# A change to a kernel

A Trainium2 kernel in Tile for eight cores. Each change is traced through the code before it is run; then its result is given, and at the end why.

## The inputs

From the reference program:

~~~python
D_MODEL = 1024
BATCH = 1
SEQ = 256
DEPTH = 2
N_MIXERS = 2
SB_HEADS = 16
SB_HEAD_DIM = D_MODEL // SB_HEADS
Q_BLOCK = 128
D_RNN = (D_MODEL * 5) // 4
LRU_BLOCKS = 10
LRU_BLOCK_W = D_RNN // LRU_BLOCKS
CONV_W = 4
LRU_C = 8.0
D_FF = ((8 * D_MODEL // 3 + 127) // 128) * 128
N_SUB = 3
MACARON_W = 0.5
EPS = 1e-6
N_SB_LAYERS = (DEPTH + 1) // 2
N_LRU_LAYERS = DEPTH // 2
kernel_name = "hybrid_stickbreak_rglru_macaron_adaln"
_drawn_inputs = setup_float32
def setup_float32(seed: int = 0) -> dict:
    key = jax.random.key(0)
    ks = jax.random.split(key, 24)
    D = D_MODEL
    f32 = jnp.float32
    nrm = lambda k, shape, s: jax.random.normal(k, shape, f32) * s
    x = nrm(ks[0], (BATCH, SEQ, D), 1.0)
    c = nrm(ks[1], (BATCH, D), 1.0)
    mod_w = nrm(ks[2], (DEPTH, D, N_SUB * 3 * D), 0.2 * D ** -0.5)
    mod_b = nrm(ks[3], (DEPTH, N_SUB * 3 * D), 0.05)
    norm_g = 1.0 + nrm(ks[4], (DEPTH, N_SUB, D), 0.02)
    ffn_w_gu = nrm(ks[5], (DEPTH, 2, D, 2 * D_FF), D ** -0.5)
    ffn_w_down = nrm(ks[6], (DEPTH, 2, D_FF, D), D_FF ** -0.5)
    sb_w_qkv = nrm(ks[7], (N_SB_LAYERS, D, 3 * D), D ** -0.5)
    sb_w_o = nrm(ks[8], (N_SB_LAYERS, D, D), D ** -0.5)
    lru_w_in = nrm(ks[9], (N_LRU_LAYERS, D, 2 * D_RNN), D ** -0.5)
    lru_conv_w = nrm(ks[10], (N_LRU_LAYERS, CONV_W, D_RNN), CONV_W ** -0.5)
    lru_conv_b = nrm(ks[11], (N_LRU_LAYERS, D_RNN), 0.02)
    lru_w_r = nrm(ks[12], (N_LRU_LAYERS, LRU_BLOCKS, LRU_BLOCK_W, LRU_BLOCK_W), LRU_BLOCK_W ** -0.5)
    lru_b_r = nrm(ks[13], (N_LRU_LAYERS, D_RNN), 0.1)
    lru_w_i = nrm(ks[14], (N_LRU_LAYERS, LRU_BLOCKS, LRU_BLOCK_W, LRU_BLOCK_W), LRU_BLOCK_W ** -0.5)
    lru_b_i = nrm(ks[15], (N_LRU_LAYERS, D_RNN), 0.1)
    a_c = jax.random.uniform(ks[16], (N_LRU_LAYERS, D_RNN), f32, 0.9, 0.999)
    a0 = a_c ** (1.0 / LRU_C)
    lru_lambda = jnp.log(a0) - jnp.log1p(-a0)
    lru_w_out = nrm(ks[17], (N_LRU_LAYERS, D_RNN, D), D_RNN ** -0.5)
    final_norm_g = 1.0 + nrm(ks[18], (D,), 0.02)
    return {"x": x, "c": c, "mod_w": mod_w, "mod_b": mod_b, "norm_g": norm_g,
            "ffn_w_gu": ffn_w_gu, "ffn_w_down": ffn_w_down,
            "sb_w_qkv": sb_w_qkv, "sb_w_o": sb_w_o,
            "lru_w_in": lru_w_in, "lru_conv_w": lru_conv_w, "lru_conv_b": lru_conv_b,
            "lru_w_r": lru_w_r, "lru_b_r": lru_b_r, "lru_w_i": lru_w_i, "lru_b_i": lru_b_i,
            "lru_lambda": lru_lambda, "lru_w_out": lru_w_out, "final_norm_g": final_norm_g}
def setup_float32(seed=0):
    import zlib
    import numpy as np
    out = dict(_drawn_inputs(seed))
    spreads = {}
    factors = {'lru_b_r': 8.0, 'lru_b_i': 3.405, 'final_norm_g': 2.909}
    for name, (base, spread) in spreads.items():
        noise = np.random.default_rng([zlib.crc32(name.encode()), seed]).standard_normal(out[name].shape)
        drawn = base * np.exp(spread * noise) if base else spread * noise
        out[name] = __import__('jax').numpy.asarray(drawn.astype(out[name].dtype))
    for name, factor in factors.items():
        out[name] = (out[name] * factor).astype(out[name].dtype)
    return out
def setup_inputs():
    return {k: jnp.asarray(v).astype(jnp.bfloat16) for k, v in setup_float32(0).items()}
~~~

## The kernel

This version passes the check below. Parts that the changes do not touch are left out, as marked.

~~~python
import numpy as np
import ml_dtypes
import concourse.bass as bass
from concourse import mybir
F32 = mybir.dt.float32
BF16 = mybir.dt.bfloat16
I32 = mybir.dt.int32
ACT = mybir.ActivationFunctionType
ALU = mybir.AluOpType
EN = mybir.EngineType
DEPTH = 4
SEED = 0.677
CF = (0.5, 1.0, 0.5, 0.25, 1.0, 0.25)
D = 1024
DFF = 2816
FS = 352
DRNN = 1280
EPS = 1e-6
SHARD8 = ("core_a", "core_b", "hbm")
def input_shard_spec():
    return {
        "ffn_w_down": (None, None, SHARD8, None),
        "sb_w_o": (None, SHARD8, None),
    }
def kernel(tc, ins, outs):
# ... lines 26 to 28 left out
    MTS = [(0, 128), (128, 128), (256, 96)]
# ... lines 30 to 42 left out
    own_d = nc.inline_tensor((own * 0.5).astype(np.float32), name="own_tab")
    import contextlib
    st = contextlib.ExitStack()
    with st:
        const = st.enter_context(tc.sbuf_pool(name="const", bufs=1))
# ... lines 48 to 50 left out
        work = st.enter_context(tc.sbuf_pool(name="work", bufs=2))
        ps = st.enter_context(tc.psum_pool(name="psgu", bufs=4))
        psy = st.enter_context(tc.psum_pool(name="psy", bufs=2))
        pss = st.enter_context(tc.psum_pool(name="pss", bufs=2))
        st.enter_context(tc.manual_schedule(engines={EN.PE, EN.Activation, EN.DVE, EN.Pool, EN.SP}))
        mbuf = [xp.tile([128, 8, 3], F32, name=f"mbuf{j}") for j in range(6)]
        hb = [[xp.tile([128, 9 if h == 0 else 8, 8, 16], BF16, name=f"hb{j}_{h}") for h in range(2)] for j in range(6)]
        rb = [[xp.tile([128, 128], F32, name=f"rb{j}_{h}") for h in range(2)] for j in range(6)]
        yb = [[xp.tile([128, D], BF16, name=f"yb{j}_{h}") for h in range(2)] for j in range(6)]
        fb = [xp.tile([128, D], BF16, name=f"fb{h}") for h in range(2)]
        shared = [t[:] for t in mbuf + fb] + [t[:] for g in (hb, rb, yb) for r in g for t in r]
        s1 = const.tile([128, 128], BF16, name="s1")
        s2 = const.tile([128, 128], BF16, name="s2")
        cs = const.tile([8, 128], BF16, name="cs")
        cstt = const.tile([128, 304], BF16, name="cstt")
        xs = const.tile([32, D], BF16, name="xs")
        x2 = ins["x"][0]
        mb = ins["mod_b"].rearrange("l (n p) -> (l n) p", p=128)
        nc.sync.dma_start(out=cs[:], in_=ins["c"].rearrange("o (c p) -> (o c) p", p=128))
        nc.scalar.dma_start(out=cstt[:], in_=cst_d[:])
        pid = nc.sync.partition_id()
        pida = nc.scalar.partition_id()
        b0 = (pid * 5) // 4
        for h in range(2):
            nc.scalar.dma_start(out=xs[16 * h:16 * h + 16, :], in_=x2[bass.ds(pida * 16 + 128 * h, 16), :])
        nc.scalar.dma_start(out=s1[:], in_=mb[0:128, :])
        nc.scalar.dma_start(out=s2[0:16, :], in_=mb[128:144, :])
        nc.scalar.dma_start(out=s2[16:64, :], in_=ins["norm_g"].rearrange("l s (c p) -> (l s c) p", p=128))
        nc.scalar.dma_start(out=s2[64:72, :], in_=ins["final_norm_g"].rearrange("(c p) -> c p", p=128))
        ident = cstt[:, 0:128]
        maskb = cstt[:, 128:256]
        sel = cstt[:, 256:272]
        epsc = cstt[:, 272:304]
        inflight = []
        def wload(dst, src):
            i = nc.sync.dma_start(out=dst, in_=src)
            if len(inflight) >= DEPTH:
                tc.add_manual_dep(i.ins, inflight[-DEPTH].ins.name,
                                  mybir.DependencyInfo(mybir.DependencyClass.Sync, mybir.DependencyReason.DATA), reason="throttle")
            inflight.append(i)
        modw = {}
        def load_mod(j, n=4):
            t = wm.tile([128, 8, 384], BF16, name="modw")
            src = ins["mod_w"][j // 3].rearrange("(kc p) n -> p kc n", p=128)
            k = 8 // n
            for a in range(n):
                wload(t[:, k * a:k * a + k, :], src[:, k * a:k * a + k, bass.ds(pid * 384 + (j % 3) * 3072, 384)])
            modw[j] = t
        wgu, wd = {}, {}
        def load_gu(f):
            t = wp.tile([128, 8, 2, FS], BF16, name=f"wgu{f % 3}")
            src = ins["ffn_w_gu"][f // 2, f % 2].rearrange("(kc p) (two n) -> p kc two n", p=128, two=2)
            for a in range(4):
                for two in range(2):
                    wload(t[:, 2 * a:2 * a + 2, two, :], src[:, 2 * a:2 * a + 2, two, bass.ds(pid * FS, FS)])
            wgu[f] = t
        def load_d(f):
            t = wp.tile([128, 3, D], BF16, name=f"wd{f % 3}")
            src = ins["ffn_w_down"][f // 2, f % 2]
            for k, n in ((0, 128), (1, 128), (2, 96)):
                wload(t[0:n, k, :], src[128 * k:128 * k + n, :])
            wd[f] = t
        load_mod(0, 2)
        load_gu(0)
        load_d(0)
        load_mod(1)
        wqkv = wp.tile([128, 8, 3, 128], BF16, name="wqkv")
        src = ins["sb_w_qkv"][0].rearrange("(kc p) (three n) -> p kc three n", p=128, three=3)
        for t3 in range(3):
            wload(wqkv[:, :, t3, :], src[:, :, t3, bass.ds(pid * 128, 128)])
        wo = wp.tile([128, D], BF16, name="wo")
        wload(wo[:], ins["sb_w_o"][0])
        load_mod(2)
        load_gu(1)
        load_d(1)
        load_mod(3)
        load_gu(2)
        load_d(2)
        load_mod(4)
        for nm, r0 in (("lru_conv_b", 80), ("lru_b_r", 82), ("lru_b_i", 84), ("lru_lambda", 86)):
            wload(s2[r0:r0 + 2, :], ins[nm].rearrange("o (n p) -> (o n) p", p=128)[bass.ds(b0, 2), :])
        cw = ins["lru_conv_w"][0].rearrange("w (n p) -> w n p", p=128)
        for tap in range(4):
            wload(s2[72 + 2 * tap:74 + 2 * tap, :], cw[tap, bass.ds(b0, 2), :])
        ownt = const.tile([128, 2], F32, name="ownt")
        wload(ownt[:], own_d[:][:, bass.ds(b0, 2)])
        win = wp.tile([128, 8, 2, 256], BF16, name="win")
        src = ins["lru_w_in"][0].rearrange("(kc p) (two n) -> p kc two n", p=128, two=2)
        for two in (1, 0):
            for a in range(2):
                wload(win[:, 4 * a:4 * a + 4, two, :], src[:, 4 * a:4 * a + 4, two, bass.ds(b0 * 128, 256)])
        wri = wp.tile([128, 2, 2, 128], BF16, name="wri")
        for a, nm in enumerate(("lru_w_r", "lru_w_i")):
            wload(wri[:, a, :, :], ins[nm][0].rearrange("n k j -> k n j")[:, bass.ds(b0, 2), :])
        wout = wp.tile([128, 2, D], BF16, name="wout")
        src = ins["lru_w_out"][0].rearrange("(n p) d -> p n d", p=128)
        for n in range(2):
            wload(wout[:, n, :], src[:, bass.ds(b0 + n, 1), :].rearrange("p o d -> p (o d)"))
        load_mod(5)
        load_gu(3)
        load_d(3)
        ones = const.tile([128, 128], BF16, name="ones")
        nc.vector.memset(ones[:], 1.0)
        zeros = const.tile([128, 256], F32, name="zeros")
        nc.gpsimd.memset(zeros[:], 0.0)
        kT = const.tile([128, 256], BF16, name="kT")
        vpad = [const.tile([128, 4, 64], BF16, name=f"vpad{h}") for h in range(2)]
        qpad = [const.tile([128, 2, 128], BF16, name=f"qpad{h}") for h in range(2)]
        xbt = const.tile([128, 2, 3 + 256], BF16, name="xbt")
        for j in range(6):
            nc.gpsimd.memset(hb[j][0][:, 8, :, :], 0.0)
        for h in range(2):
            nc.gpsimd.memset(vpad[h][:], 0.0)
            nc.gpsimd.memset(qpad[h][:], 0.0)
        nc.gpsimd.memset(xbt[:, :, 0:3], 0.0)
        Qt = [[const.tile([128, 257], F32, name=f"Q{h}{hd}") for hd in range(2)] for h in range(2)]
        for h in range(2):
            for hd in range(2):
                nc.gpsimd.memset(Qt[h][hd][:, 128 * h + 128:128 * h + 129], 1.0)
        hsc = [const.tile([128, 2, 128], F32, name=f"hsc{h}") for h in range(2)]
        lp = const.tile([128, 16], F32, name="lp")
        diag = const.tile([128, 4, 2, 128], BF16, name="diag")
        cps = pss.tile([128, 8], BF16, name="s")
        nc.tensor.transpose(cps[:], cs[:], ident[0:8, 0:8])
        cT = const.tile([128, 8], BF16, name="cT")
        nc.scalar.activation(cT[:], cps[:], ACT.Silu)
        X = [const.tile([128, 8, 16], F32, name=f"X{h}") for h in range(2)]
        xps = ps.tile([128, 8, 32], BF16, name="gu")
        for c in range(8):
            nc.tensor.transpose(xps[:, c, :], xs[:, 128 * c:128 * c + 128], ident[0:32, 0:32])
        for h in range(2):
            nc.vector.tensor_copy(X[h][:], xps[:, :, 16 * h:16 * h + 16])
        modb = const.tile([128, 144], F32, name="modb")
        p1 = pss.tile([128, 128], BF16, name="s")
        nc.tensor.transpose(p1[:], s1[:], ident)
        nc.vector.tensor_copy(modb[:, 0:128], p1[:])
        p2 = pss.tile([128, 72], BF16, name="s")
        nc.tensor.transpose(p2[:], s2[0:72, :], ident[0:72, 0:72])
        nc.vector.tensor_copy(modb[:, 128:144], p2[:, 0:16])
        ng = const.tile([128, 56], F32, name="ng")
        nc.vector.tensor_scalar(ng[:], p2[:, 16:72], 32.0, None, ALU.mult)
        with tc.collective(replica_groups=groups, shared_outs=shared, sems=48) as cc:
            sems = list(cc.sems)
            V = {}
            XA = {}
            prm = {}
            S = {}
            def bc(ap):
                return ap.unsqueeze(2).to_broadcast([128, 8, 16])
            def mod_mm(j):
                mp = pss.tile([128, 3], F32, name="s")
                t = modw[j]
                for m in range(3):
                    for kc in range(8):
                        nc.tensor.matmul(mp[:, m:m + 1], lhsT=t[:, kc, 128 * m:128 * m + 128],
                                         rhs=cT[:, kc:kc + 1], start=(kc == 0), stop=(kc == 7))
                mine = work.tile([128, 3], F32, name="modmine")
                nc.vector.tensor_copy(mine[:], mp[:])
                inc = cc.remote_dma_broadcast_einops(mbuf[j][:], mine[:], remote_sem=sems[j], repeat="R p f -> S p R f")
                cc.wait_inc(sems[j], inc, acquire=[mbuf[j][:]])
            def mod_fin(j):
                v = const.tile([128, 24], F32, name=f"V{j}")
                nc.vector.tensor_tensor(v[:], mbuf[j][:].rearrange("p r f -> p (r f)"), modb[:, 24 * j:24 * j + 24], op=ALU.add)
                A = const.tile([128, 8], F32, name=f"A{j}")
                nc.vector.scalar_tensor_tensor(A[:], v[:, 8:16], 1.0, ng[:, 8 * j:8 * j + 8], op0=ALU.add, op1=ALU.mult)
                nc.vector.tensor_copy(hb[j][0][:, 8, :, 0], v[:, 0:8])
                G = const.tile([128, 8], F32, name=f"G{j}")
                cf = CF[j]
                nc.vector.tensor_scalar(G[:], v[:, 16:24], 1.0, cf, ALU.add, ALU.mult)
                V[j] = (A[:], G[:])
                if j > 0:
                    GA = const.tile([128, 8], F32, name=f"GA{j}")
                    nc.vector.tensor_tensor(GA[:], V[j - 1][1], A[:], op=ALU.mult)
                    V[j] = (A[:], G[:], GA[:])
            def pre_xa(j, h):
                t = work.tile([128, 8, 16], F32, name="xa")
                nc.vector.tensor_tensor(t[:], X[h][:], bc(V[j][0]), op=ALU.mult)
                XA[j, h] = t
            def hsend(j, h, hs):
                dst = hb[j][h]
                sem = sems[6 + 2 * j + h]
                inc = cc.remote_dma_broadcast_einops(dst[:, 0:8].rearrange("p r c t -> p r (c t)"), hs[:].rearrange("p c t -> p (c t)"),
                                                     remote_sem=sem, repeat="R p f -> S p R f")
                cc.wait_inc(sem, inc, acquire=[dst[:, 0:8]])
            def first_send(h):
                hs = work.tile([128, 8, 16], BF16, name="hs")
                nc.vector.tensor_tensor(hs[:], X[h][:], bc(V[0][0]), op=ALU.mult)
                hsend(0, h, hs)
            def recv(j, h):
                src = yb[j][h]
                sp = pss.tile([128, 8, 16], F32, name="s")
                for c in range(8):
                    nc.tensor.matmul(sp[:, c, :], lhsT=src[:, 128 * c:128 * c + 128], rhs=sel, start=True, stop=True)
                if j < 5:
                    u2 = work.tile([128, 8, 16], F32, name="u2")
                    nc.vector.tensor_tensor(u2[:], sp[:], bc(V[j + 1][2]), op=ALU.mult)
                    hs = work.tile([128, 8, 16], BF16, name="hs")
                    nc.vector.tensor_tensor(hs[:], u2[:], XA[j + 1, h][:], op=ALU.add)
                    hsend(j + 1, h, hs)
                u = work.tile([128, 8, 16], F32, name="u")
                nc.vector.tensor_tensor(u[:], sp[:], bc(V[j][1]), op=ALU.mult)
                nc.vector.tensor_tensor(X[h][:], X[h][:], u[:], op=ALU.add)
            def rsqrt(out, sp, shape):
                k = 2.0 ** -65 * SEED
                r0 = work.tile(shape, F32, name="r0")
                a = work.tile(shape, F32, name="ra")
                p = work.tile(shape, F32, name="rp")
                nc.vector.tensor_scalar(r0[:].bitcast(I32), sp.bitcast(I32), 1, -1, ALU.arith_shift_right, ALU.bitwise_xor)
                nc.vector.scalar_tensor_tensor(a[:], r0[:], -k, r0[:], op0=ALU.mult, op1=ALU.mult)
                nc.vector.scalar_tensor_tensor(a[:], a[:], -k, sp, op0=ALU.mult, op1=ALU.mult)
                nc.vector.tensor_scalar(p[:], a[:], -0.375 * k, 1.25 * k, ALU.mult, ALU.add)
                nc.vector.tensor_tensor(p[:], p[:], a[:], op=ALU.mult)
                nc.vector.scalar_tensor_tensor(out, p[:], -1.875 * k, r0[:], op0=ALU.add, op1=ALU.mult)
            def stat_mm(j, h):
                sq = work.tile([128, 8, 16], BF16, name="sq")
                nc.scalar.activation(sq[:], X[h][:], ACT.Square)
                sp = pss.tile([128, 16], F32, name="s")
                nc.tensor.matmul(sp[:], lhsT=ones[:], rhs=epsc[:, 0:16], start=True, stop=False)
                nc.tensor.matmul(sp[:], lhsT=ones[:], rhs=epsc[:, 16:32], start=False, stop=False)
                for c in range(8):
                    nc.tensor.matmul(sp[:], lhsT=ones[:], rhs=sq[:, c, :], start=False, stop=(c == 7))
                S["st", h] = sp
            def stat_send(j, h):
                R = work.tile([128, 16], F32, name="R")
                rsqrt(R[:], S["st", h][:], [128, 16])
                dst = rb[j][h]
                sem = sems[18 + 2 * j + h]
                inc = cc.remote_dma_broadcast_einops(dst[:].rearrange("p (r t) -> p r t", r=8), R[:], remote_sem=sem, repeat="R p f -> S p R f")
                cc.wait_inc(sem, inc, acquire=[dst[:]])
            def down_mm(h, kts, which, last):
                if ("yp", h) not in S:
                    S["yp", h] = [psy.tile([128, 512], F32, name="y") for n in range(2)]
                for i in which:
                    for n in range(2):
                        l, r = kts[i]
                        nc.tensor.matmul(S["yp", h][n][:], lhsT=l, rhs=r[:, 512 * n:512 * n + 512], start=(i == 0), stop=(i == last))
            def y_send(j, h):
                yp = S.pop(("yp", h))
                ysb = work.tile([128, D], BF16, name="ysb")
                nc.scalar.copy(ysb[:, 0:512], yp[0][:])
                nc.vector.tensor_copy(ysb[:, 512:1024], yp[1][:])
                dst = yb[j][h]
                sem = sems[30 + 2 * j + h]
                inc = cc.remote_dma_broadcast_einops(dst[:], ysb[:], remote_sem=sem, rearrange="R (S t) d -> S (R t) d", sizes={"t": 16})
                cc.wait_inc(sem, inc, acquire=[dst[:]])
            def mv(j, h, kc):
                return hb[j][h][:, :, kc, :]
            def wid(h):
                return 144 if h == 0 else 128
            def rbc(j, h, n):
                return rb[j][h][:].unsqueeze(1).to_broadcast([128, n, 128])
            def gu_mm(j, h, f, i):
                m0, msz = MTS[i]
                gp = ps.tile([128, 2, 144], F32, name="gu")
                for two in range(2):
                    for kc in range(8):
                        nc.tensor.matmul(gp[0:msz, two, 0:wid(h)], lhsT=wgu[f][:, kc, two, m0:m0 + msz], rhs=mv(j, h, kc),
                                         start=(kc == 0), stop=(kc == 7))
                S["gp", h, i] = gp
            def gu_post(j, h, f, i):
                m0, msz = MTS[i]
                gp = S["gp", h, i]
                if i == 0:
                    S["act", h] = work.tile([128, 3, 128], BF16, name="act")
                if h == 0:
                    bt = work.tile([128, 2], F32, name=f"bgu{i}")
                    nc.vector.tensor_copy(bt[0:msz], gp[0:msz, :, 128])
                    S["bgu", i] = bt
                bt = S["bgu", i]
                g2 = work.tile([128, 2, 128], F32, name="gur")
                nc.vector.tensor_tensor(g2[0:msz], gp[0:msz, :, 0:128], rbc(j, h, 2)[0:msz], op=ALU.mult)
                sg = work.tile([128, 128], F32, name="sg")
                if j not in (3, 5):
                    nc.scalar.activation(sg[0:msz, :], g2[0:msz, 0], ACT.Silu, bias=bt[0:msz, 0:1])
                else:
                    if h == 0:
                        hbt = work.tile([128, 1], F32, name=f"hbt{i}")
                        nc.vector.tensor_scalar(hbt[0:msz], bt[0:msz, 0:1], 0.5, None, ALU.mult)
                        S["hbt", i] = hbt
                    th = work.tile([128, 128], F32, name="sth")
                    nc.scalar.activation(th[0:msz, :], g2[0:msz, 0], ACT.Tanh, bias=S["hbt", i][0:msz, 0:1], scale=0.5)
                    nc.scalar.activation(g2[0:msz, 0], g2[0:msz, 0], ACT.Identity, bias=bt[0:msz, 0:1])
                    nc.vector.scalar_tensor_tensor(sg[0:msz, :], th[0:msz, :], 1.0, g2[0:msz, 0], op0=ALU.add, op1=ALU.mult)
                nc.vector.scalar_tensor_tensor(S["act", h][0:msz, i, :], g2[0:msz, 1], bt[0:msz, 1:2], sg[0:msz, :], op0=ALU.add, op1=ALU.mult)
            def ffn_down(j, h, f, which):
                act = S["act", h]
                down_mm(h, [(act[0:msz, i, :], wd[f][0:msz, i, :]) for i, (m0, msz) in enumerate(MTS)], which, 2)
            def ffn_events(j, f):
                return [
                    (0.0, lambda h: gu_mm(j, h, f, 0)),
                    (1.0, lambda h: gu_mm(j, h, f, 1)),
                    (1.1, lambda h: gu_post(j, h, f, 0)),
                    (2.1, lambda h: gu_mm(j, h, f, 2)),
                    (2.2, lambda h: gu_post(j, h, f, 1)),
                    (3.2, lambda h: gu_post(j, h, f, 2)),
                    (3.4, lambda h: ffn_down(j, h, f, (0, 1))),
                    (4.4, lambda h: ffn_down(j, h, f, (2,))),
                    (4.9, lambda h: y_send(j, h)),
                ]
            def qkv_mm(j, h):
                qk = ps.tile([128, 2, 144], F32, name="gu")
                vp = ps.tile([128, 144], F32, name="gu")
                for t3, dst in ((0, qk[:, 0]), (1, qk[:, 1]), (2, vp)):
                    for kc in range(8):
                        nc.tensor.matmul(dst[:, 0:wid(h)], lhsT=wqkv[:, kc, t3, :], rhs=mv(j, h, kc), start=(kc == 0), stop=(kc == 7))
                S["qk", h] = qk, vp
            def qkv_post(j, h):
                qk, vp = S["qk", h]
                if h == 0:
                    bt = work.tile([128, 3], F32, name="bqkv")
# ... lines 361 to 364 left out
                g2 = work.tile([128, 2, 128], F32, name="gur")
# ... lines 366 to 369 left out
                vs = work.tile([128, 128], F32, name="sg")
                nc.vector.tensor_tensor(vs[:], vp[:, 0:128], rb[j][h][:], op=ALU.mult)
                vt = work.tile([128, 128], BF16, name="vt")
                nc.scalar.activation(vt[:], vs[:], ACT.Identity, bias=bt[:, 2:3])
                S["vt", h] = vt
            def z_mm(j, h):
                L = 128 * (h + 1)
                for hd in range(2):
                    zp = ps.tile([128, 256], F32, name="gu")
                    if h == 1:
                        nc.tensor.matmul(zp[:, 0:128], lhsT=qpad[h][:, hd, :], rhs=kT[:, 0:128], start=True, stop=True)
                    nc.tensor.matmul(zp[:, L - 128:L], lhsT=qpad[h][:, hd, :], rhs=kT[:, L - 128:L], start=True, stop=False)
                    nc.tensor.matmul(zp[:, L - 128:L], lhsT=ident, rhs=maskb, start=False, stop=True)
                    S["z", h, hd] = zp
            def stick(j, h):
                L = 128 * (h + 1)
                ths = []
                for hd in range(2):
                    th = work.tile([128, 256], F32, name="th")
                    nc.scalar.activation(th[:, 0:L], S["z", h, hd][:, 0:L], ACT.Tanh, scale=1.0 / 16.0)
                    ths.append(th)
                for hd in range(2):
                    th = ths[hd]
                    nc.vector.tensor_scalar(th[:, 0:L], th[:, 0:L], -0.5, 0.5, ALU.mult, ALU.add)
                    Q = Qt[h][hd]
                    nc.vector.tensor_tensor_scan(Q[:, 0:L][:, ::-1], th[:, 0:L][:, ::-1], zeros[:, 0:L], 1.0, op0=ALU.mult, op1=ALU.add)
                    w = work.tile([128, 256], BF16, name="w")
                    nc.vector.tensor_tensor(w[:, 0:L], Q[:, 1:L + 1], Q[:, 0:L], op=ALU.subtract)
                    S["w", h, hd] = w
            def v_tr(j, h):
                vtp = ps.tile([128, 128], BF16, name="gu")
                nc.tensor.transpose(vtp[:], S["vt", h][:], ident)
                nc.scalar.copy(vpad[h][:, 0:4:3, :], vtp[:].rearrange("p (a b) -> p a b", a=2))
            def o_mm(j, h):
                wts = []
                for hd in range(2):
                    for b in range(h + 1):
                        wtp = ps.tile([128, 128], BF16, name="gu")
                        nc.tensor.transpose(wtp[:], S["w", h, hd][:, 128 * b:128 * b + 128], ident)
                        wt = work.tile([128, 128], BF16, name=f"wt{hd}{b}")
                        nc.scalar.copy(wt[:], wtp[:])
                        wts.append((hd, b, wt))
                op = ps.tile([128, 128], F32, name="gu")
# ... lines 413 to 415 left out
                oT = work.tile([128, 128], BF16, name="oT")
                nc.vector.tensor_copy(oT[:], op[:])
                S["oT", h] = oT
            attn_events = [
                (0.0, lambda h: qkv_mm(1, h)),
                (1.2, lambda h: qkv_post(1, h)),
                (1.9, lambda h: z_mm(1, h)),
                (2.3, lambda h: v_tr(1, h)),
                (2.4, lambda h: stick(1, h)),
                (3.8, lambda h: o_mm(1, h)),
                (5.0, lambda h: down_mm(h, [(S["oT", h][:], wo[:])], (0,), 0)),
                (5.3, lambda h: y_send(1, h)),
            ]
            def lru_setup():
                p3 = pss.tile([128, 128], BF16, name="s")
                nc.tensor.transpose(p3[:, 0:96], s2[0:96, :], ident[0:96, 0:96])
                nc.vector.tensor_copy(lp[:], p3[:, 72:88])
                for tap in range(4):
                    for n in range(2):
                        nc.gpsimd.tensor_scalar(diag[:, tap, n, :], ident, lp[:, 2 * tap + n:2 * tap + n + 1], None, ALU.mult)
                hb2 = const.tile([128, 4], F32, name="hb2")
                nc.vector.tensor_scalar(hb2[:], lp[:, 10:14], 0.5, None, ALU.mult)
                ab = const.tile([128, 2], F32, name="ab")
                nc.vector.scalar_tensor_tensor(ab[:], lp[:, 14:16], -1.0, lp[:, 14:16], op0=ALU.mult, op1=ALU.max)
                ee = const.tile([128, 2], F32, name="ee")
                nc.scalar.activation(ee[:], ab[:], ACT.Exp, scale=-1.0)
                ll = const.tile([128, 2], F32, name="ll")
                nc.scalar.activation(ll[:], ee[:], ACT.Ln, bias=1.0)
                mx = const.tile([128, 2], F32, name="mx")
                nc.vector.tensor_scalar(mx[:], lp[:, 14:16], -1.0, 0.0, ALU.mult, ALU.max)
                spl = const.tile([128, 2], F32, name="spl")
                nc.vector.tensor_tensor(spl[:], mx[:], ll[:], op=ALU.add)
                m4 = const.tile([128, 2], F32, name="m4")
                nc.vector.tensor_scalar(m4[:], spl[:], -4.0, None, ALU.mult)
                prm["hb2"], prm["m4"] = hb2, m4
            def W2(nm, dt=F32):
                return work.tile([128, 2, 128], dt, name=nm)
            def win_mm(j, h, two):
                p = ps.tile([128, 2, 144], F32, name="gu")
                for n in range(2):
                    for kc in range(8):
                        nc.tensor.matmul(p[:, n, 0:wid(h)], lhsT=win[:, kc, two, 128 * n:128 * n + 128], rhs=mv(j, h, kc),
                                         start=(kc == 0), stop=(kc == 7))
                S["win", two, h] = p
            def win_post(j, h, two):
                p = S["win", two, h]
                if h == 0:
                    bt = work.tile([128, 2], F32, name=f"bw{two}")
# ... lines 464 to 476 left out
            def conv_mm(j, h):
                cp = ps.tile([128, 2, 128], F32, name="gu")
                for n in range(2):
                    for tap in range(4):
                        nc.tensor.matmul(cp[:, n, :], lhsT=diag[:, tap, n, :], rhs=xbt[:, n, 128 * h + tap:128 * h + tap + 128],
                                         start=(tap == 0), stop=(tap == 3))
                xc = W2("xc", BF16)
                for n in range(2):
                    nc.vector.tensor_scalar(xc[:, n, :], cp[:, n, :], lp[:, 8 + n:9 + n], None, ALU.add)
                S["xc", h] = xc
            def ri_mm(j, h):
                xc = S["xc", h]
                rp = ps.tile([128, 2, 128], F32, name="gu")
                ip = ps.tile([128, 2, 128], F32, name="gu")
                for a, p in ((0, rp), (1, ip)):
                    for n in range(2):
                        nc.tensor.matmul(p[:, n, :], lhsT=wri[:, a, n, :], rhs=xc[:, n, :], start=True, stop=True)
                S["ri", h] = rp, ip
# ... lines 495 to 518 left out
            def lru_scan(j, h):
                aa, tl, thi, a2 = S["lru", h]
                gs = S["gs", h]
                nc.vector.scalar_tensor_tensor(a2[:], tl[:], 0.5, thi[:], op0=ALU.mult, op1=ALU.mult)
                yy = W2("yy", BF16)
                for n in range(2):
                    init = 0.0 if h == 0 else hsc[0][:, n, 127:128]
                    nc.vector.tensor_tensor_scan(hsc[h][:, n, :], aa[:, n, :], a2[:, n, :], init, op0=ALU.mult, op1=ALU.add)
                    nc.vector.scalar_tensor_tensor(yy[:, n, :], gs[:, n, :], ownt[:, n:n + 1], hsc[h][:, n, :], op0=ALU.mult, op1=ALU.mult)
                S["yy", h] = yy
            def lru_out(j, h):
                yy = S["yy", h]
                down_mm(h, [(yy[:, n, :], wout[:, n, :]) for n in range(2)], (0, 1), 1)
# ... lines 532 to 543 left out
            def fin_stat(h):
                sq = work.tile([128, 8, 16], BF16, name="sq")
                nc.scalar.activation(sq[:], X[h][:], ACT.Square)
                sp = pss.tile([16, 1], F32, name="s")
                nc.tensor.matmul(sp[:], lhsT=epsc[:, 0:16], rhs=ones[:, 0:1], start=True, stop=False)
                nc.tensor.matmul(sp[:], lhsT=epsc[:, 16:32], rhs=ones[:, 0:1], start=False, stop=False)
                for c in range(8):
                    nc.tensor.matmul(sp[:], lhsT=sq[:, c, :], rhs=ones[:, 0:1], start=False, stop=(c == 7))
                xa = work.tile([128, 8, 16], BF16, name="hs")
                nc.vector.tensor_tensor(xa[:], X[h][:], bc(ng[:, 48:56]), op=ALU.mult)
                tp = ps.tile([16, D], BF16, name="gu")
                for c in range(8):
                    nc.tensor.transpose(tp[:, 128 * c:128 * c + 128], xa[:, c, :], ident)
                R = work.tile([16, 1], F32, name="Rf")
                rsqrt(R[:], sp[:], [16, 1])
                ot = work.tile([128, D], BF16, name="ysb")
                nc.scalar.activation(ot[0:16, 0:512], tp[:, 0:512], ACT.Copy, scale=R[:, 0:1])
                nc.vector.tensor_scalar(ot[0:16, 512:1024], tp[:, 512:1024], R[:, 0:1], None, ALU.mult)
                sem = sems[42 + h]
                inc = cc.remote_dma_broadcast_einops(fb[h][:], ot[0:16, :], remote_sem=sem, repeat="R t d -> S (R t) d")
                cc.wait_inc(sem, inc, acquire=[fb[h][:]])
            def fin_out(h):
                nc.sync.dma_start(out=out[128 * h:128 * h + 128, :], in_=fb[h][:])
            ev = []
            OFF = 5.6
            subs = [(ffn_events(0, 0), 11.2), (attn_events, 11.0), (ffn_events(2, 1), 11.2),
                    (ffn_events(3, 2), 11.2), (lru_events, 12.5), (ffn_events(5, 3), 11.2)]
            base = 0.0
            mod_mm(0)
            for h in range(2):
                stat_mm(0, h)
            stat_send(0, 0)
            mod_fin(0)
            first_send(0)
            first_send(1)
            stat_send(0, 1)
            for j, (evs, per) in enumerate(subs):
                for h in range(2):
                    b = base + OFF * h
                    for t, f in evs:
                        ev.append((b + t, f, (h,)))
                    nb = b + per
                    ev.append((nb - 4.3, recv, (j, h)))
                    if j < 5:
                        ev.append((nb - 2.9, stat_mm, (j + 1, h)))
                        ev.append((nb - 1.8, stat_send, (j + 1, h)))
                        ev.append((base + 5.0 + 0.1 * h, pre_xa, (j + 1, h)))
                    else:
                        ev.append((nb - 4.0, fin_stat, (h,)))
                        ev.append((nb - 1.0, fin_out, (h,)))
                if j < 5:
                    ev.append((base + (4.3 if j == 0 else 2.05), mod_mm, (j + 1,)))
                    ev.append((base + (6.0 if j == 0 else 4.6), mod_fin, (j + 1,)))
                    if j == 0:
                        ev[-1] = (base + 4.95, mod_fin, (1,))
                if j == 3:
                    ev.append((base + 1.9, lru_setup, ()))
                base += per
            ev.sort(key=lambda e: e[0])
            for t, f, a in ev:
                f(*a)
~~~

## The check

Each version is built for the chip and then run in the instruction-level simulator with its race detector on. The run must end, and the outputs must be finite and agree with the reference within bounds. A version can fail by a data race, a semaphore race, a deadlock, NaN or inf, wrong values, a read of memory that it has not written, or a refusal by the build. The simulator fills memory that was never written with NaN and refuses most reads of bytes that still belong to an earlier tile. Tile gives a tile its slot at its first write; tiles of one tag take their slots in the order in which the code first writes them, while other ready work may be reordered; a deadlock over slots is found when the kernel is built.

## Change 1, to the kernel above

~~~diff
--- before.py
+++ after.py
@@ -8,7 +8,6 @@
 ACT = mybir.ActivationFunctionType
 ALU = mybir.AluOpType
 EN = mybir.EngineType
-DEPTH = 4
 SEED = 0.677
 CF = (0.5, 1.0, 0.5, 0.25, 1.0, 0.25)
 D = 1024
@@ -77,6 +76,9 @@
         nc.scalar.dma_start(out=s2[0:16, :], in_=mb[128:144, :])
         nc.scalar.dma_start(out=s2[16:64, :], in_=ins["norm_g"].rearrange("l s (c p) -> (l s c) p", p=128))
         nc.scalar.dma_start(out=s2[64:72, :], in_=ins["final_norm_g"].rearrange("(c p) -> c p", p=128))
+        lam = const.tile([2, 128], BF16, name="lam")
+        b0a = (pida * 5) // 4
+        nc.scalar.dma_start(out=lam[:], in_=ins["lru_lambda"].rearrange("o (n p) -> (o n) p", p=128)[bass.ds(b0a, 2), :])
         ident = cstt[:, 0:128]
         maskb = cstt[:, 128:256]
         sel = cstt[:, 256:272]
@@ -84,8 +86,9 @@
         inflight = []
         def wload(dst, src):
             i = nc.sync.dma_start(out=dst, in_=src)
-            if len(inflight) >= DEPTH:
-                tc.add_manual_dep(i.ins, inflight[-DEPTH].ins.name,
+            depth = 4 if len(inflight) < 14 else 3
+            if len(inflight) >= depth:
+                tc.add_manual_dep(i.ins, inflight[-depth].ins.name,
                                   mybir.DependencyInfo(mybir.DependencyClass.Sync, mybir.DependencyReason.DATA), reason="throttle")
             inflight.append(i)
         modw = {}
@@ -113,6 +116,13 @@
         load_mod(0, 2)
         load_gu(0)
         load_d(0)
+        for nm, r0 in (("lru_conv_b", 80), ("lru_b_r", 82), ("lru_b_i", 84)):
+            wload(s2[r0:r0 + 2, :], ins[nm].rearrange("o (n p) -> (o n) p", p=128)[bass.ds(b0, 2), :])
+        cw = ins["lru_conv_w"][0].rearrange("w (n p) -> w n p", p=128)
+        for tap in range(4):
+            wload(s2[72 + 2 * tap:74 + 2 * tap, :], cw[tap, bass.ds(b0, 2), :])
+        ownt = const.tile([128, 2], F32, name="ownt")
+        wload(ownt[:], own_d[:][:, bass.ds(b0, 2)])
         load_mod(1)
         wqkv = wp.tile([128, 8, 3, 128], BF16, name="wqkv")
         src = ins["sb_w_qkv"][0].rearrange("(kc p) (three n) -> p kc three n", p=128, three=3)
@@ -127,13 +137,6 @@
         load_gu(2)
         load_d(2)
         load_mod(4)
-        for nm, r0 in (("lru_conv_b", 80), ("lru_b_r", 82), ("lru_b_i", 84), ("lru_lambda", 86)):
-            wload(s2[r0:r0 + 2, :], ins[nm].rearrange("o (n p) -> (o n) p", p=128)[bass.ds(b0, 2), :])
-        cw = ins["lru_conv_w"][0].rearrange("w (n p) -> w n p", p=128)
-        for tap in range(4):
-            wload(s2[72 + 2 * tap:74 + 2 * tap, :], cw[tap, bass.ds(b0, 2), :])
-        ownt = const.tile([128, 2], F32, name="ownt")
-        wload(ownt[:], own_d[:][:, bass.ds(b0, 2)])
         win = wp.tile([128, 8, 2, 256], BF16, name="win")
         src = ins["lru_w_in"][0].rearrange("(kc p) (two n) -> p kc two n", p=128, two=2)
         for two in (1, 0):
@@ -173,7 +176,10 @@
         cps = pss.tile([128, 8], BF16, name="s")
         nc.tensor.transpose(cps[:], cs[:], ident[0:8, 0:8])
         cT = const.tile([128, 8], BF16, name="cT")
-        nc.scalar.activation(cT[:], cps[:], ACT.Silu)
+        cth = const.tile([128, 8], F32, name="cth")
+        nc.scalar.activation(cth[:], cps[:], ACT.Tanh, scale=0.5)
+        nc.vector.tensor_scalar(cth[:], cth[:], 0.5, 0.5, ALU.mult, ALU.add)
+        nc.vector.tensor_tensor(cT[:], cps[:], cth[:], op=ALU.mult)
         X = [const.tile([128, 8, 16], F32, name=f"X{h}") for h in range(2)]
         xps = ps.tile([128, 8, 32], BF16, name="gu")
         for c in range(8):
@@ -189,6 +195,23 @@
         nc.vector.tensor_copy(modb[:, 128:144], p2[:, 0:16])
         ng = const.tile([128, 56], F32, name="ng")
         nc.vector.tensor_scalar(ng[:], p2[:, 16:72], 32.0, None, ALU.mult)
+        def lam_setup():
+            lps = pss.tile([128, 2], BF16, name="s")
+            nc.tensor.transpose(lps[:], lam[:], ident[0:2, 0:2])
+            nc.vector.tensor_copy(lp[:, 14:16], lps[:])
+            ab = const.tile([128, 2], F32, name="ab")
+            nc.vector.scalar_tensor_tensor(ab[:], lp[:, 14:16], -1.0, lp[:, 14:16], op0=ALU.mult, op1=ALU.max)
+            ee = const.tile([128, 2], F32, name="ee")
+            nc.scalar.activation(ee[:], ab[:], ACT.Exp, scale=-1.0)
+            ll = const.tile([128, 2], F32, name="ll")
+            nc.scalar.activation(ll[:], ee[:], ACT.Ln, bias=1.0)
+            mx = const.tile([128, 2], F32, name="mx")
+            nc.vector.tensor_scalar(mx[:], lp[:, 14:16], -1.0, 0.0, ALU.mult, ALU.max)
+            spl = const.tile([128, 2], F32, name="spl")
+            nc.vector.tensor_tensor(spl[:], mx[:], ll[:], op=ALU.add)
+            m4 = const.tile([128, 2], F32, name="m4")
+            nc.vector.tensor_scalar(m4[:], spl[:], -4.0, None, ALU.mult)
+            return m4
         with tc.collective(replica_groups=groups, shared_outs=shared, sems=48) as cc:
             sems = list(cc.sems)
             V = {}
@@ -210,21 +233,22 @@
                 cc.wait_inc(sems[j], inc, acquire=[mbuf[j][:]])
             def mod_fin(j):
                 v = const.tile([128, 24], F32, name=f"V{j}")
-                nc.vector.tensor_tensor(v[:], mbuf[j][:].rearrange("p r f -> p (r f)"), modb[:, 24 * j:24 * j + 24], op=ALU.add)
+                nc.gpsimd.tensor_tensor(v[:], mbuf[j][:].rearrange("p r f -> p (r f)"), modb[:, 24 * j:24 * j + 24], op=ALU.add)
                 A = const.tile([128, 8], F32, name=f"A{j}")
-                nc.vector.scalar_tensor_tensor(A[:], v[:, 8:16], 1.0, ng[:, 8 * j:8 * j + 8], op0=ALU.add, op1=ALU.mult)
-                nc.vector.tensor_copy(hb[j][0][:, 8, :, 0], v[:, 0:8])
+                nc.gpsimd.tensor_scalar(A[:], v[:, 8:16], 1.0, None, ALU.add)
+                nc.gpsimd.tensor_tensor(A[:], A[:], ng[:, 8 * j:8 * j + 8], op=ALU.mult)
+                nc.gpsimd.tensor_copy(hb[j][0][:, 8, :, 0], v[:, 0:8])
                 G = const.tile([128, 8], F32, name=f"G{j}")
                 cf = CF[j]
-                nc.vector.tensor_scalar(G[:], v[:, 16:24], 1.0, cf, ALU.add, ALU.mult)
+                nc.gpsimd.tensor_scalar(G[:], v[:, 16:24], 1.0, cf, ALU.add, ALU.mult)
                 V[j] = (A[:], G[:])
                 if j > 0:
                     GA = const.tile([128, 8], F32, name=f"GA{j}")
-                    nc.vector.tensor_tensor(GA[:], V[j - 1][1], A[:], op=ALU.mult)
+                    nc.gpsimd.tensor_tensor(GA[:], V[j - 1][1], A[:], op=ALU.mult)
                     V[j] = (A[:], G[:], GA[:])
             def pre_xa(j, h):
                 t = work.tile([128, 8, 16], F32, name="xa")
-                nc.vector.tensor_tensor(t[:], X[h][:], bc(V[j][0]), op=ALU.mult)
+                nc.gpsimd.tensor_tensor(t[:], X[h][:], bc(V[j][0]), op=ALU.mult)
                 XA[j, h] = t
             def hsend(j, h, hs):
                 dst = hb[j][h]
@@ -255,12 +279,15 @@
                 r0 = work.tile(shape, F32, name="r0")
                 a = work.tile(shape, F32, name="ra")
                 p = work.tile(shape, F32, name="rp")
-                nc.vector.tensor_scalar(r0[:].bitcast(I32), sp.bitcast(I32), 1, -1, ALU.arith_shift_right, ALU.bitwise_xor)
-                nc.vector.scalar_tensor_tensor(a[:], r0[:], -k, r0[:], op0=ALU.mult, op1=ALU.mult)
-                nc.vector.scalar_tensor_tensor(a[:], a[:], -k, sp, op0=ALU.mult, op1=ALU.mult)
-                nc.vector.tensor_scalar(p[:], a[:], -0.375 * k, 1.25 * k, ALU.mult, ALU.add)
-                nc.vector.tensor_tensor(p[:], p[:], a[:], op=ALU.mult)
-                nc.vector.scalar_tensor_tensor(out, p[:], -1.875 * k, r0[:], op0=ALU.add, op1=ALU.mult)
+                v = nc.vector
+                return [
+                    lambda: v.tensor_scalar(r0[:].bitcast(I32), sp.bitcast(I32), 1, -1, ALU.arith_shift_right, ALU.bitwise_xor),
+                    lambda: v.scalar_tensor_tensor(a[:], r0[:], -k, r0[:], op0=ALU.mult, op1=ALU.mult),
+                    lambda: v.scalar_tensor_tensor(a[:], a[:], -k, sp, op0=ALU.mult, op1=ALU.mult),
+                    lambda: v.tensor_scalar(p[:], a[:], -0.375 * k, 1.25 * k, ALU.mult, ALU.add),
+                    lambda: v.tensor_tensor(p[:], p[:], a[:], op=ALU.mult),
+                    lambda: v.scalar_tensor_tensor(out, p[:], -1.875 * k, r0[:], op0=ALU.add, op1=ALU.mult),
+                ]
             def stat_mm(j, h):
                 sq = work.tile([128, 8, 16], BF16, name="sq")
                 nc.scalar.activation(sq[:], X[h][:], ACT.Square)
@@ -270,9 +297,13 @@
                 for c in range(8):
                     nc.tensor.matmul(sp[:], lhsT=ones[:], rhs=sq[:, c, :], start=False, stop=(c == 7))
                 S["st", h] = sp
+            def newton(h, i):
+                if i == 0:
+                    S["R", h] = work.tile([128, 16], F32, name="R")
+                    S["nw", h] = rsqrt(S["R", h][:], S["st", h][:], [128, 16])
+                S["nw", h][i]()
             def stat_send(j, h):
-                R = work.tile([128, 16], F32, name="R")
-                rsqrt(R[:], S["st", h][:], [128, 16])
+                R = S["R", h]
                 dst = rb[j][h]
                 sem = sems[18 + 2 * j + h]
                 inc = cc.remote_dma_broadcast_einops(dst[:].rearrange("p (r t) -> p r t", r=8), R[:], remote_sem=sem, repeat="R p f -> S p R f")
@@ -288,7 +319,8 @@
                 yp = S.pop(("yp", h))
                 ysb = work.tile([128, D], BF16, name="ysb")
                 nc.scalar.copy(ysb[:, 0:512], yp[0][:])
-                nc.vector.tensor_copy(ysb[:, 512:1024], yp[1][:])
+                nc.vector.tensor_copy(ysb[:, 640:1024], yp[1][:, 128:512])
+                nc.scalar.copy(ysb[:, 512:640], yp[1][:, 0:128])
                 dst = yb[j][h]
                 sem = sems[30 + 2 * j + h]
                 inc = cc.remote_dma_broadcast_einops(dst[:], ysb[:], remote_sem=sem, rearrange="R (S t) d -> S (R t) d", sizes={"t": 16})
@@ -331,6 +363,10 @@
                     nc.scalar.activation(th[0:msz, :], g2[0:msz, 0], ACT.Tanh, bias=S["hbt", i][0:msz, 0:1], scale=0.5)
                     nc.scalar.activation(g2[0:msz, 0], g2[0:msz, 0], ACT.Identity, bias=bt[0:msz, 0:1])
                     nc.vector.scalar_tensor_tensor(sg[0:msz, :], th[0:msz, :], 1.0, g2[0:msz, 0], op0=ALU.add, op1=ALU.mult)
+                S["gpb", h, i] = g2, sg, bt
+            def gu_postb(j, h, f, i):
+                m0, msz = MTS[i]
+                g2, sg, bt = S["gpb", h, i]
                 nc.vector.scalar_tensor_tensor(S["act", h][0:msz, i, :], g2[0:msz, 1], bt[0:msz, 1:2], sg[0:msz, :], op0=ALU.add, op1=ALU.mult)
             def ffn_down(j, h, f, which):
                 act = S["act", h]
@@ -340,9 +376,12 @@
                     (0.0, lambda h: gu_mm(j, h, f, 0)),
                     (1.0, lambda h: gu_mm(j, h, f, 1)),
                     (1.1, lambda h: gu_post(j, h, f, 0)),
+                    (1.8, lambda h: gu_postb(j, h, f, 0)),
                     (2.1, lambda h: gu_mm(j, h, f, 2)),
                     (2.2, lambda h: gu_post(j, h, f, 1)),
+                    (2.9, lambda h: gu_postb(j, h, f, 1)),
                     (3.2, lambda h: gu_post(j, h, f, 2)),
+                    (3.9, lambda h: gu_postb(j, h, f, 2)),
                     (3.4, lambda h: ffn_down(j, h, f, (0, 1))),
                     (4.4, lambda h: ffn_down(j, h, f, (2,))),
                     (4.9, lambda h: y_send(j, h)),
@@ -428,26 +467,14 @@
             ]
             def lru_setup():
                 p3 = pss.tile([128, 128], BF16, name="s")
-                nc.tensor.transpose(p3[:, 0:96], s2[0:96, :], ident[0:96, 0:96])
-                nc.vector.tensor_copy(lp[:], p3[:, 72:88])
+                nc.tensor.transpose(p3[:, 0:86], s2[0:86, :], ident[0:86, 0:86])
+                nc.vector.tensor_copy(lp[:, 0:14], p3[:, 72:86])
                 for tap in range(4):
                     for n in range(2):
-                        nc.gpsimd.tensor_scalar(diag[:, tap, n, :], ident, lp[:, 2 * tap + n:2 * tap + n + 1], None, ALU.mult)
+                        nc.vector.tensor_scalar(diag[:, tap, n, :], ident, lp[:, 2 * tap + n:2 * tap + n + 1], None, ALU.mult)
                 hb2 = const.tile([128, 4], F32, name="hb2")
                 nc.vector.tensor_scalar(hb2[:], lp[:, 10:14], 0.5, None, ALU.mult)
-                ab = const.tile([128, 2], F32, name="ab")
-                nc.vector.scalar_tensor_tensor(ab[:], lp[:, 14:16], -1.0, lp[:, 14:16], op0=ALU.mult, op1=ALU.max)
-                ee = const.tile([128, 2], F32, name="ee")
-                nc.scalar.activation(ee[:], ab[:], ACT.Exp, scale=-1.0)
-                ll = const.tile([128, 2], F32, name="ll")
-                nc.scalar.activation(ll[:], ee[:], ACT.Ln, bias=1.0)
-                mx = const.tile([128, 2], F32, name="mx")
-                nc.vector.tensor_scalar(mx[:], lp[:, 14:16], -1.0, 0.0, ALU.mult, ALU.max)
-                spl = const.tile([128, 2], F32, name="spl")
-                nc.vector.tensor_tensor(spl[:], mx[:], ll[:], op=ALU.add)
-                m4 = const.tile([128, 2], F32, name="m4")
-                nc.vector.tensor_scalar(m4[:], spl[:], -4.0, None, ALU.mult)
-                prm["hb2"], prm["m4"] = hb2, m4
+                prm["hb2"] = hb2
             def W2(nm, dt=F32):
                 return work.tile([128, 2, 128], dt, name=nm)
             def win_mm(j, h, two):
@@ -555,7 +582,8 @@
                 for c in range(8):
                     nc.tensor.transpose(tp[:, 128 * c:128 * c + 128], xa[:, c, :], ident)
                 R = work.tile([16, 1], F32, name="Rf")
-                rsqrt(R[:], sp[:], [16, 1])
+                for f in rsqrt(R[:], sp[:], [16, 1]):
+                    f()
                 ot = work.tile([128, D], BF16, name="ysb")
                 nc.scalar.activation(ot[0:16, 0:512], tp[:, 0:512], ACT.Copy, scale=R[:, 0:1])
                 nc.vector.tensor_scalar(ot[0:16, 512:1024], tp[:, 512:1024], R[:, 0:1], None, ALU.mult)
@@ -572,11 +600,18 @@
             mod_mm(0)
             for h in range(2):
                 stat_mm(0, h)
-            stat_send(0, 0)
+            for i in range(6):
+                for h in range(2):
+                    newton(h, i)
+            for h in range(2):
+                stat_send(0, h)
+            prm["m4"] = lam_setup()
             mod_fin(0)
             first_send(0)
             first_send(1)
-            stat_send(0, 1)
+            warm = psy.tile([128, 512], F32, name="y")
+            for i in range(9):
+                nc.tensor.matmul(warm[:, 0:304], lhsT=ident, rhs=cstt[:], start=True, stop=True)
             for j, (evs, per) in enumerate(subs):
                 for h in range(2):
                     b = base + OFF * h
@@ -586,18 +621,18 @@
                     ev.append((nb - 4.3, recv, (j, h)))
                     if j < 5:
                         ev.append((nb - 2.9, stat_mm, (j + 1, h)))
-                        ev.append((nb - 1.8, stat_send, (j + 1, h)))
+                        for i in range(6):
+                            ev.append((nb - 2.4 + 0.2 * i, newton, (h, i)))
+                        ev.append((nb - 1.0, stat_send, (j + 1, h)))
                         ev.append((base + 5.0 + 0.1 * h, pre_xa, (j + 1, h)))
                     else:
                         ev.append((nb - 4.0, fin_stat, (h,)))
                         ev.append((nb - 1.0, fin_out, (h,)))
                 if j < 5:
                     ev.append((base + (4.3 if j == 0 else 2.05), mod_mm, (j + 1,)))
-                    ev.append((base + (6.0 if j == 0 else 4.6), mod_fin, (j + 1,)))
-                    if j == 0:
-                        ev[-1] = (base + 4.95, mod_fin, (1,))
-                if j == 3:
-                    ev.append((base + 1.9, lru_setup, ()))
+                    ev.append((base + (4.95 if j == 0 else 4.0), mod_fin, (j + 1,)))
+                if j == 1:
+                    ev.append((base + 4.5, lru_setup, ()))
                 base += per
             ev.sort(key=lambda e: e[0])
             for t, f, a in ev:
~~~

### Trace

1. The hunks in order.
   - `DEPTH` goes. `wload` uses `depth = 4 if len(inflight) < 14 else 3`.
   - New const tile `lam` [2,128] BF16, loaded on the ACT queue through `b0a`.
   - The bias, conv and `ownt` loads move ahead of `load_mod(1)`; the lambda row load leaves `s2`.
   - `cT` is built from Tanh plus two DVE ops through new `cth`.
   - `lam_setup` takes a `pss` "s" tile and writes `lp[:, 14:16]`, `ab`..`m4`.
   - `mod_fin` and `pre_xa` move from DVE to Pool.
   - `rsqrt` returns six lambdas; `newton` runs one; `stat_send` only sends.
   - `y_send` splits `yp[1]` between DVE (128:512) and ACT (0:128).
   - `gu_post` loses its last op to `gu_postb`, at 1.8, 2.9 and 3.9.
   - `lru_setup` shrinks to 86 rows, builds `diag` on DVE and moves to j == 1.
   - `fin_stat` runs the six lambdas in a loop.
   - The prologue is reordered, and `warm` (tag "y") takes nine matmuls.
   - Event times of `newton`, `stat_send`, `mod_fin` change.

2. Throttle. `load_mod(0, 2)` makes indices 0-1, `load_gu(0)` 2-9, `load_d(0)` 10-12, conv_b 13. Index 13 waits on 9; index 14 on `inflight[-3]` = 11; index 15 on 12. Could index 10 be lost, as no later load waits on it? The edge only limits loads in flight. `wd[0]`'s reader is ordered by its own dependency on the tile, which Tile generates. There is no index error, since the list holds 14 when -3 is first used.

3. Lambda. For core 7, `b0a` = 35//4 = 8, so `bass.ds(8, 2)` covers rows 8-9 of 10. Core 0 takes 0-1. The expression is built from `pida`, the scalar engine's own id. The transpose of `lam[:]` with `ident[0:2, 0:2]` gives [128,2] BF16: even count, one aligned word. `lp[:, 14:16]` then has the same meaning as `p3[:, 86:88]` had.

4. `s2` rows. The new transpose reads rows 0:86. Writers: 0:16 mod_b, 16:64 norm_g, 64:72 final norm, 72:80 taps, 80:86 conv_b, b_r, b_i. All are written, all earlier in code. `p3[:, 72:86]` goes to `lp[:, 0:14]`, so 8:10 is conv_b and 10:14 the two gate biases, matching `lp[:, 10:14]` in `hb2`. The count 86 is even. Rows 86-87 are read by nobody in the printed lines.

5. `prm`. `prm["m4"]` is set in the prologue, `prm["hb2"]` at base1+4.5, both long before j = 4. Their reader, lru_act, is left out; the names are unchanged.

6. `cT`. silu(x) = x(0.5 tanh(x/2)+0.5), which the three ops compute. The last DVE op has one PSUM input (`cps`) and one SBUF input (`cth`), within the Trainium skill's limit of one PSUM tensor input. ACT's read of `cps` precedes DVE's through `cth`.

7. Pool ops. Does any touch PSUM, which the Trainium skill forbids for GpSimd? Operands are `mbuf`, `modb`, `v`, `A`, `ng`, `hb`, `G`, `GA`, `X`, `xa`: all from `const`, `work` or `xp`; the first two are SBUF pools, and `mbuf` and `hb` are DMA targets, which PSUM cannot be. The fused op became add then multiply, same value. Every Pool chain stays in the same partitions, so each Q7 core reads what it wrote itself. `A` and `XA` reach DVE through tracked tiles. `mbuf` is acquired by `cc.wait_inc`, which names the buffer and no engine; the next reader in code is now on Pool.

8. Could Pool block itself, waiting on `mbuf` with a needed send behind it? In code, `mod_mm(0)` and its send precede `mod_fin(0)`; for j+1 the send is at 2.05 (4.3 for j = 0) and the fin at 4.0 (4.95). Every core runs the same order, so all eight sends precede every wait. No cycle appears, whichever engine issues sends.

9. `pre_xa(j+1, h)` at base+5.0/5.1 follows `mod_fin(j+1)` at 4.0 or 4.95, so `V[j+1]` exists. It must see X after `recv(j-1, 1)`: that is at base+1.3 (previous base +5.6+per-4.3). `recv(j, 0)` comes after it, at base+6.7 or later. Two "xa" slots, two live tiles: tile (j+1,0) takes the slot whose reader `recv(j-1,0)` is earlier.

10. Newton slots. Prologue: i = 0 makes r0, ra, rp, R for h = 0 and then h = 1, two tiles per tag with bufs=2. First writes run h0, h1 for each. Steady state: h0 runs at nb-2.4 to nb-1.4, h1 5.6 later, so they do not interleave. `stat_send` at nb-1.0 follows i = 5. It reads `S["R", h]`, written by the lambda at i = 5. The last pair, j = 4 and h = 1, ends at base5+4.6; `fin_stat(0)` is at base5+7.2.

11. The "s" slots. Prologue order: cps 0, p1 1, p2 0, mp 1, st0 0, st1 1, lps 0. lps needs st0's last reader, `newton(0, 2)`, which is emitted first and depends only on PE work already issued. Steady state: `S["st", h]` lives from nb-2.9 to nb-2.0. For h = 1 that is next base+2.7 to +3.6; `mod_mm` is at +2.05, `lru_setup` at base1+4.5. No third tile falls inside, and each reader precedes the reuse in code.

12. `warm` occupies one of two "y" slots and has no reader; PE writes 304 of 512 columns, 1216 bytes in one bank. The next down product takes the other slot, then warm's after its last matmul. Nothing reads unwritten columns. `maskb` as moving data against `ident` is a product `z_mm` already forms, so it introduces no new values.

13. `y_send`: DVE and ACT read the same bank `yp[1]`. Is that a collision? The Trainium skill says ACT and DVE on one bank and quadrant at once raise `PSUM_COLLISION`, reads included. Both reads are of one tile, and Tile serializes any same-bank pair of two engines within a tensor, so ACT waits for the DVE copy. Columns 0:512, 512:640 and 640:1024 cover `ysb` entirely and once. The slot is released after both accessors.

14. `gu_postb`. Sorted order: post0 1.1, postb0 1.8, post1 2.2, postb1 2.9, post2 3.2, down(0,1) 3.4, postb2 3.9, down(2) 4.4. Each `act` third is written before its matmul. One "gur" and one "sg" tile is live at a time in FFN; h1 starts at 5.6, after 4.9. Lambdas there capture j, f and no loop `i`.

15. `lru_setup` on DVE: `ident` BF16 times an fp32 [P,1] scalar is legal. `diag` is read by `conv_mm` at j = 4. New SBUF is 256 plus 32 bytes per partition, small. In `fin_stat`, `f` is local.

16. Weighing: no place gave a fault. The riskiest new access is the shared read of `yp[1]`, closed by Tile's bank tracking over `nc.scalar.copy(ysb[:, 512:640], yp[1][:, 0:128])`. Next is Pool's read of `mbuf`, covered by `acquire=[mbuf[j][:]]`. What remains is unseen code and the builder's handling of the Pool moves. The forecast is a pass.

Verdict before the run: it passes the check (chance of passing: 83 in 100).

### Result

The version passed the check.

## Why change 1 passed

A near version read memory that it had not written, or went out of bounds:

~~~text
concourse.bass_interp.WorkerFailure: Worker process crashed during simulation: 1 (exit code 1), 2 (exit code 1), 3 (exit code 1), 4 (exit code 1), 5 (exit code 1), 6 (exit code 1), 7 (exit code 1), 8 (exit code 1)
Worker 1 raised ValueError: s2_165: access pattern [[256, 4], [1, 256]] at element offset 9216, with 2-byte elements, spans bytes [0, 512) of each partition, counted from the tensor's first byte there, but the tensor's bytes there are [0, 256). On trn2 a run past the end does not wrap into the next partition: it lands on whatever is allocated after the tensor in the same one. Keep the access inside the tensor, or allocate one tensor that covers the whole range
[cut]
~~~

From that version to this one:

~~~diff
--- before.py
+++ after.py
@@ -119,6 +119,7 @@
         for nm, r0 in (("lru_conv_b", 80), ("lru_b_r", 82), ("lru_b_i", 84)):
             wload(s2[r0:r0 + 2, :], ins[nm].rearrange("o (n p) -> (o n) p", p=128)[bass.ds(b0, 2), :])
-        wload(s2[72:80, :].rearrange("(w n) p -> w n p", n=2),
-              ins["lru_conv_w"][0].rearrange("w (n p) -> w n p", p=128)[:, bass.ds(b0, 2), :])
+        cw = ins["lru_conv_w"][0].rearrange("w (n p) -> w n p", p=128)
+        for tap in range(4):
+            wload(s2[72 + 2 * tap:74 + 2 * tap, :], cw[tap, bass.ds(b0, 2), :])
         ownt = const.tile([128, 2], F32, name="ownt")
         wload(ownt[:], own_d[:][:, bass.ds(b0, 2)])
~~~

The change moves the conv-weight loads into `s2`, together with `ownt`, ahead of `load_mod(1)`, and this is where the near version broke. The passing form is `cw[tap, bass.ds(b0, 2), :]` into `s2[72 + 2 * tap:74 + 2 * tap, :]`. Each of the four DMAs names two whole partitions of 128 BF16 elements, bytes [0, 256) of each, and together they fill rows 72 to 79.

The near version used one DMA with `s2[72:80, :].rearrange("(w n) p -> w n p", n=2)`. That puts `n`, a partition step, in a later dimension. The message shows the result: `[[256, 4], [1, 256]]` at element offset 9216 (72 × 128), so the leading dimension steps two rows and each run is 256 elements, bytes [0, 512) where the tensor has [0, 256).

The rule is in the message and in the Trainium skill's SBUF and DMA pages: partitions come from dim 0 alone, and a run past the end continues in the same partition. The odd rows 73, 75, 77 and 79 would not get their data.

The move of `mod_fin` to Pool holds because `acquire=[mbuf[j][:]]` binds this core's later reads of that buffer to the count, whichever engine reads.

On a chip. No chip run of this version is shown, and a pass in the simulator leaves that open.

The trace in hindsight. The forecast was right. Step 4 covers the deciding rows with "72:80 taps", but checks only that they are written and never tests the shape of the destination pattern, which is what separates the two versions. Step 7 carries the Pool reads through `acquire=`.

Step 9 is right: "`recv(j, 0)` comes after it, at base+6.7 or later". With per 11.0 for `attn_events`, nb-4.3 is base+6.7; that figure is right, so the order stands. Its "base+1.3" is 5.6-4.3, also right. 

The result settles the doubts left in step 16: the shared read of `yp[1]` and the Pool moves passed the simulator. Step 5 rested on the omitted lru_act for the reader of `prm`.

To carry over. When small DMA loads into an SBUF tile are moved or merged, check that the SBUF side steps partitions only in its first dimension and that each run ends within the tensor's row, as well as that every row has a writer.
